# A change to a kernel

A Trainium2 kernel in Tile. Each change is traced through the code before it is run; then its result is given, and at the end why.

## The inputs

From the reference program:

~~~python
D_MODEL = 1024
BATCH = 1
SEQ = 256
DEPTH = 1
CHUNK = 64
EPS = 1e-6
D_MIX = D_MODEL
D_A = D_MIX // 2
A_HEADS = 4
A_HEAD_DIM = D_A // A_HEADS
GMLP_BLOCK = 128
D_B = D_MIX - D_A
B_HEADS = 4
B_KEY_DIM = D_B // B_HEADS
B_VAL_DIM = D_B // B_HEADS
D_BK = B_HEADS * B_KEY_DIM
D_BV = B_HEADS * B_VAL_DIM
D_IN = 2 * D_A + 2 * D_BK + 2 * D_BV
N_GROUPS = 4
EXPERTS_PER_GROUP = 8
N_EXPERTS = N_GROUPS * EXPERTS_PER_GROUP
TOP_K_IN_GROUP = 2
D_EXPERT = D_MODEL // 2
MOE_BLOCK = 256
DEPTH_2 = 2
N_MIXERS = 2
N_NSA_LAYERS = (DEPTH_2 + 1) // 2
N_DIFF_LAYERS = DEPTH_2 // 2
HEAD_DIM = 64
ROPE_DIM = HEAD_DIM // 4
ROPE_THETA = 500000.0
NSA_HEADS = D_MODEL // HEAD_DIM
NSA_GROUPS = 4
NSA_HPG = NSA_HEADS // NSA_GROUPS
CMP_BLOCK = 32
CMP_STRIDE = 16
CMP_HIDDEN = 2 * HEAD_DIM
SEL_BLOCK = 64
SEL_TOPK = 16
WINDOW = 512
NSA_Q_CHUNK = 64
NSA_Q_W = NSA_HEADS * HEAD_DIM
NSA_KV_W = NSA_GROUPS * HEAD_DIM
NSA_IN = NSA_Q_W + 6 * NSA_KV_W + 3 * NSA_HEADS
ATT_BLOCK = 128
def setup_inputs(seed=0):
    out = dict(first_inputs(seed))
    for name, value in second_inputs(seed + 1).items():
        if name != "x":
            out[name + "_2"] = value
    return out
def setup_inputs(seed=0):
    import zlib
    import numpy as np
    out = dict(_drawn_inputs(seed))
    spreads = {}
    factors = {'gmlp_v_gain': 2.845,
     'hgrn_lower_bounds': 5.428,
     'b_group_router': 8.0,
     'b_expert_router': 4.302,
     'ln_mix_g_2': 8.0,
     'ln_mlp_g_2': 2.899,
     'b_ada_2': 2.717,
     'nsa_b_gate_2': 8.0,
     'nsa_q_gain_2': 8.0,
     'nsa_k_gain_2': 8.0,
     'nsa_pe_k_2': 8.0,
     'nsa_pe_v_2': 3.435,
     'diff_q_gain_2': 8.0,
     'diff_k_gain_2': 8.0,
     'diff_lk1_2': 3.779,
     'diff_lq2_2': 8.0,
     'diff_lk2_2': 8.0,
     'diff_subln_g_2': 171.012}
    for name, (base, spread) in spreads.items():
        noise = np.random.default_rng([zlib.crc32(name.encode()), seed]).standard_normal(out[name].shape)
        drawn = base * np.exp(spread * noise) if base else spread * noise
        out[name] = __import__('jax').numpy.asarray(drawn.astype(out[name].dtype))
    for name, factor in factors.items():
        out[name] = (out[name] * factor).astype(out[name].dtype)
    return out
~~~

## The kernel

This version passes the check below. Parts that the changes do not touch are left out, as marked.

~~~python
import itertools
import math
from contextlib import ExitStack
import numpy as np
import concourse.bass as bass
import concourse.tile as tile
from concourse import mybir
from concourse.bass import ds
from concourse.masks import make_identity
from concourse._compat import with_exitstack
F32 = mybir.dt.float32
F32R = mybir.dt.float32r
# ... lines 13 to 19 left out
AX = mybir.AxisListType
PSUM = bass.MemoryType.PSUM
P = 128
T = 256
D = 1024
KD = D // P
# ... lines 26 to 32 left out
def block_kernel(ctx: ExitStack, tc: tile.TileContext, A: dict, out: bass.AP):
    nc = tc.nc
    const = ctx.enter_context(tc.tile_pool(name="const", bufs=1, reuse_waits="tile"))
    ring = ctx.enter_context(tc.tile_pool(name="ring", bufs=RING))
    acc_pool = ctx.enter_context(tc.tile_pool(name="acc", bufs=4, space=PSUM))
    mm_pool = ctx.enter_context(tc.tile_pool(name="mm", bufs=4, space=PSUM))
    split = ctx.enter_context(tc.tile_pool(name="split", bufs=3, reuse_waits="tile"))
    small = ctx.enter_context(tc.tile_pool(name="small", bufs=2, reuse_waits="tile"))
    scratch = ctx.enter_context(tc.tile_pool(name="scratch", bufs=4, reuse_waits="tile"))
    def mm(shape=(P, 512), name="mm"):
        return mm_pool.tile(list(shape), F32, tag="mm", name=name)
    def acc(shape=(P, 512), name="acc"):
        return acc_pool.tile(list(shape), F32, tag="acc", name=name)
    def sc(shape=(P, 512), name="sc"):
        return scratch.tile(list(shape), F32, tag="sc", name=name)
# ... lines 48 to 50 left out
    ident = const.tile([P, P], F32, name="ident")
# ... lines 52 to 58 left out
    def vec_group(items):
# ... lines 60 to 72 left out
        vcols.append(const.tile([P, P], F32, name=f"cols{g}"))
        vused.append(n)
    def vec_columns(g):
        ps = mm(name="vcps")
# ... lines 77 to 103 left out
    def halves(t):
        c = t.shape[2]
        n = max(1, 1024 // c)
        got = []
        for k0 in range(0, t.shape[1], n):
            v = t[:, k0 : min(k0 + n, t.shape[1]), :]
            w = v.shape[1] * c
            hi = split.tile([P, 1024], F32R, tag="whi", name="whi")[:, :w].rearrange("p (k c) -> p k c", c=c)
            lo = split.tile([P, 1024], F32R, tag="wlo", name="wlo")[:, :w].rearrange("p (k c) -> p k c", c=c)
# ... lines 113 to 119 left out
    ada_at = [0, 0, 0.0]
# ... lines 121 to 129 left out
    def ada_tiles(behind=None):
        ada_close()
        v, q, _ = ada_at
# ... lines 133 to 135 left out
        ps = mm(name="adaps")[:, :T]
# ... lines 137 to 153 left out
        nc.vector.tensor_tensor(ada_acc, ada_acc, ps, op=ALU.add)
# ... lines 155 to 171 left out
    def ada_half(behind=None):
        for _ in ada_tiles(behind):
            pass
# ... lines 175 to 179 left out
    def ada_vector(acc):
        ada_close()
        v, q, _ = ada_at
# ... lines 183 to 186 left out
        for kk in range(2):
# ... lines 188 to 192 left out
        ada_at[1] = q + 1
# ... lines 194 to 261 left out
    def norm_chunk(k, r, gain, bias=None):
# ... lines 263 to 273 left out
    def normed(r, gain, bias=None):
        for k in range(KD):
            norm_chunk(k, r, gain, bias)
    def transposed(src, sink, pairs=range(KD // 2)):
        for kk in pairs:
            ps = mm((P, 2, T), name="tps")
            for j in range(2):
                k = 2 * kk + j
                for m in range(2):
                    nc.tensor.transpose(ps[:, j, m * P : (m + 1) * P], src[m][:, k * P : (k + 1) * P], ident)
            sink(kk, ps)
# ... lines 285 to 291 left out
    def proj_T_steps(w, c0, outs, n=512):
# ... lines 293 to 306 left out
    def proj_T(w, c0, outs, n=512):
        for _ in proj_T_steps(w, c0, outs, n):
            pass
    def proj_steps(w, c0, outs, n=512):
        for k0, t in colblock(w, c0, n):
            for k1, hi, lo in halves(t):
                for kk in range(hi.shape[1]):
                    k = k0 + k1 + kk
                    for m in range(2):
                        for i, (a, b) in enumerate(passes((hi, lo), (hT_hi, hT_lo))):
                            nc.tensor.matmul(
                                outs[m],
                                b[:, k, m * P : (m + 1) * P],
                                a[:, kk, :],
                                start=(k == 0 and i == 0),
                                stop=(k == KD - 1 and i == 2),
                            )
                    yield
    def proj(w, c0, outs, n=512):
        for _ in proj_steps(w, c0, outs, n):
            pass
    def rows(w, r0, outs, acts, a0, first, after=None):
# ... lines 329 to 351 left out
    def add_pair(pr, bank, gate=None):
# ... lines 353 to 362 left out
    def closing(banks, gate=None, st=None, each=None):
# ... lines 364 to 377 left out
    def steps(gen, n):
        for _ in range(n):
            if next(gen, 0) is None:
                chains.tick()
    def split_out(parts, kk, ps, scale=None):
        hi, lo = (t[:, kk : kk + ps.shape[1], :] for t in parts)
# ... lines 384 to 389 left out
    def out_early(w, r0, got, gate=None):
# ... lines 391 to 411 left out
    def out_late(w, r0, got, gate=None, st=None, each=None):
# ... lines 413 to 416 left out
    class Chains:
        def __init__(self):
            self.live = []
        def add(self, gen, wait=0):
            self.live.append([wait, gen])
        def tick(self, n=1):
            for c in list(self.live):
                c[0] -= n
                while c[0] <= 0:
                    got = next(c[1], None)
                    if got is None:
                        self.live.remove(c)
                        break
                    c[0] += got
# ... lines 431 to 433 left out
    chains = Chains()
    ready = set()
    def need(what):
        while what not in ready:
            assert chains.live
            chains.tick()
    def ticking(steps, n=1):
        for _ in steps:
            chains.tick(n)
    wr = const.tile([P, KD, 36], F32, name="wr")
    brt = const.tile([P, 36], F32, name="brt")
    with tc.tile_pool(name="pa", bufs=1, reuse_waits="tile") as pa:
        def pt(name, shape=(P, 4, T), tag=None, dt=F32):
# ... lines 447 to 543 left out
        def hgrn():
# ... lines 545 to 565 left out
            br = pt("br", (P, 16, 64), "f")
# ... lines 567 to 633 left out
            outs = []
# ... lines 635 to 695 left out
        ps = mm((P, 4, P), name="wsps")
# ... lines 697 to 723 left out
        for n, _ in enumerate(proj_steps(w_in, 0, ups)):
# ... lines 725 to 775 left out
    with (
        tc.tile_pool(name="more", bufs=MORE, reuse_waits="tile") as more,
        tc.tile_pool(name="pb", bufs=1, reuse_waits="tile") as pb,
        tc.tile_pool(name="pe", bufs=2, reuse_waits="tile") as pe,
    ):
        def bt(name, shape, dt=F32, tag=None):
# ... lines 782 to 843 left out
        def natural(h, behind=None):
            s = slice(h * 512, (h + 1) * 512)
            for m in range(2):
                ps = route[h][m]
                hi = y_hi[:, m, s]
# ... lines 849 to 853 left out
                else:
                    with tc.issue_after(behind.ins):
                        nc.vector.scalar_tensor_tensor(
                            y_lo[:, m, s], ps, r2[:, m : m + 1], hi.bitcast(F32), op0=ALU.mult, op1=ALU.subtract
                        )
        natural(0)
        for _ in range(2):
            ada_half([route["last"]])
# ... lines 862 to 869 left out
        nc.gpsimd.tensor_tensor(gex, lgg[:, :, 0:4], gtop[:, :, 0:1].to_broadcast([P, 2, 4]), op=ALU.subtract)
        nc.scalar.activation(gex, gex, AF.Exp)
        ex2 = bt("ex2", (P, 2, 1))
        nc.gpsimd.tensor_tensor(ex2, etop[:, :, 1:2], etop[:, :, 0:1], op=ALU.subtract)
        nc.scalar.activation(ex2, ex2, AF.Exp)
        def token_weights():
            gsum = bt("gsum", (P, 2, 1))
            with tc.issue_after(first_hot[0].ins):
                nc.vector.tensor_reduce(gsum, gex, axis=AX.X, op=ALU.add)
# ... lines 879 to 881 left out
            nc.vector.reciprocal(w1, den)
# ... lines 883 to 889 left out
            nc.vector.tensor_reduce(rmx, rank, axis=AX.XY, op=ALU.max)
            rps = mm(name="rps")
            nc.tensor.transpose(rps[0:1, 0:P], rmx, ident)
            rtop = bt("rtop", (1, 1))
            nc.vector.tensor_reduce(rtop, rps[0:1, 0:P], axis=AX.X, op=ALU.max)
# ... lines 895 to 898 left out
        tiles = {}
        rings = itertools.cycle([ring] * 2 + [more] * MORE + [ring] * (RING - 2))
        def load_expert(e, part):
            if part == "d" and e == NE - 1:
                v = wd_all[e].rearrange("(k p) c -> p k c", p=P)
                tiles[e, part] = [load(v[:, :, i : i + 512], 512, next(rings)) for i in (0, 512)]
            elif part == "d":
                v = wd_all[e].rearrange("(k p) c -> p k c", p=P)
                tiles[e, part] = [load(v[:, i : i + 2, :], D, next(rings)) for i in (0, 2)]
            else:
                v = (wg_all if part == "g" else wu_all)[e].rearrange("(k p) c -> p k c", p=P)
                tiles[e, part] = [load(v[:, i : i + 4, :], 512, next(rings)) for i in (0, 4)]
# ... lines 911 to 913 left out
        order.append((NE - 1, "d"))
# ... lines 915 to 917 left out
        def past_slots():
            rv = nc.values_load(rint[0:1, 0:1], min_val=0, max_val=T)
            with tc.If(rv > SLOTS):
                rb2 = mm(name="rbps")
                spread(r2, rb2[:, 0:T])
                n2T = [sc((P, 2, T), name="n2T") for _ in range(4)]
                for k in range(KD):
# ... lines 925 to 935 left out
                with tc.For_i(0, NE, 1) as ei:
                    wps = mm(name="owps")
                    for m in range(2):
                        nc.tensor.matmul(
                            wps[:, m * P : (m + 1) * P],
                            over[:, m, 0:1].to_broadcast([P, P]),
                            ident,
# ... lines 943 to 948 left out
                    for part in range(2):
                        wgt = [split.tile([P, 1024], F32R, tag="whi", name="og").bitcast(F32) for _ in range(2)]
                        wut = [split.tile([P, 1024], F32R, tag="wlo", name="ou").bitcast(F32) for _ in range(2)]
# ... lines 952 to 959 left out
                        for f in range(2):
                            gp = mm((P, 2, T), name="ogp")
                            for s, w in enumerate((wgt, wut)):
                                for k in range(KD):
                                    nc.tensor.matmul(
                                        gp[:, s, :],
# ... lines 966 to 968 left out
                                        stop=(k == KD - 1),
                                    )
                            o = oh[:, 2 * part + f, :]
                            nc.scalar.activation(o, gp[:, 0, :], AF.Silu)
                            nc.vector.tensor_tensor(o, o, gp[:, 1, :], op=ALU.mult)
                            nc.vector.tensor_tensor(o, o, wrow, op=ALU.mult)
                    for half in range(2):
                        wdt = []
                        for i in range(2):
# ... lines 978 to 985 left out
                            wdt.append(t)
# ... lines 987 to 1003 left out
        sums = [acc((P, 2, T), name="sums") for _ in range(4)]
# ... lines 1005 to 1008 left out
        def gather(q4):
            hot = pe.tile([P, 2, 4, SLOTS], F32R, tag="hot", name="hot", bufs=1)
# ... lines 1011 to 1017 left out
            if q4 == 0:
                natural(1, one_hot)
                first_hot.append(one_hot)
            xg = pe.tile([P, KD, 4 * SLOTS], F32, tag="xg", name="xg")
            for kk in range(KD // 2):
# ... lines 1023 to 1036 left out
                for j in range(2):
# ... lines 1038 to 1040 left out
                    else:
                        nc.scalar.activation(xg[:, k, :], ps[:, j, :], AF.Copy, scale=g2[:, k : k + 1])
            gathered[q4] = xg
            return hot
        def weigh(q4, hot):
            hw = pe.tile([P, 2, 4, SLOTS], F32, tag="hw", name="hw", bufs=1)
# ... lines 1047 to 1052 left out
            for pr in range(2):
                ps = mm((P, 2, 256), name="wps")
                for m in range(2):
                    nc.tensor.transpose(
                        ps[:, 0, m * P : (m + 1) * P],
                        hw[:, m, 2 * pr : 2 * pr + 2, :].rearrange("p e s -> p (e s)"),
                        ident,
                    )
                sw = pe.tile([P, T], F32, tag="sw", name="sw", bufs=4)
                nc.vector.tensor_copy(sw, ps[:, 0, :])
                weighted[2 * q4 + pr] = sw
        def gate_up(e):
# ... lines 1065 to 1067 left out
            gt, ut = tiles.pop((e, "g")), tiles.pop((e, "u"))
            for s, w in enumerate((gt, ut)):
                for k in range(KD):
                    for j in range(2):
                        nc.tensor.matmul(
# ... lines 1073 to 1076 left out
                            stop=(k == KD - 1 and s == 1),
# ... lines 1078 to 1082 left out
        def hidden_T(h):
            ps = mm((P, 2, 256), name="htps")
            for c in range(2):
                nc.tensor.transpose(ps[:, 0, c * P : (c + 1) * P], h[:, c * P : (c + 1) * P], ident)
            hT = pe.tile([P, 2, P], F32, tag="hT", name="hT")
            nc.scalar.copy(hT, ps[:, 0, :].rearrange("p (c t) -> p c t", c=2))
            return hT
        def down_proj(e, h):
            hT = hidden_T(h)
            dt = tiles.pop((e, "d"))
# ... lines 1093 to 1104 left out
            if e2 == 0:
                ysb[e // 2] = pe.tile([P, D], F32, tag="ysb", name="ysb")
            t = ysb[e // 2]
            nc.vector.tensor_copy(t[e2 * 64 : e2 * 64 + 64, 0:512], dps[0:64, :])
            nc.scalar.copy(t[e2 * 64 : e2 * 64 + 64, 512:1024], dps[64:128, :])
        def combine(pr, after=None, chunks=range(KD)):
# ... lines 1111 to 1122 left out
        def last_expert(h, after):
            hT = hidden_T(h)
            t = ysb[NE // 2 - 1]
            for half, w in enumerate(tiles.pop((NE - 1, "d"))):
# ... lines 1127 to 1139 left out
                done = nc.scalar.copy(t[64:128, c0 + 256 : c0 + 512], dps[64:128, 0:256])
                held["first"] = {"act": done}
# ... lines 1142 to 1147 left out
        for e in range(NE + 1):
# ... lines 1149 to 1166 left out
            if e == 8:
                with ExitStack() as es:
                    for ins in (silu, prod, loaded[-1]):
                        es.enter_context(tc.issue_after(ins.ins))
                    def kt_(name, shape, dt=F32):
                        return const.tile(list(shape), dt, name=name)
                    identb = kt_("identb", (P, P), BF16)
                    nc.vector.tensor_copy(identb, ident)
                    cmask = kt_("cmask", (P, 2, P), BF16)
                    nc.gpsimd.memset(cmask, 0.0)
                    for i in range(2):
                        nc.gpsimd.affine_select(
                            cmask[:, i, :], cmask[:, i, :], pattern=[[-1, P]], compare_op=ALU.is_ge, fill=NEG, base=0, channel_multiplier=1
# ... lines 1180 to 1207 left out
                    def rope_tables(name, gain):
                        g = sc((P, 16), name="rg")
                        nc.sync.dma_start(g, gain[:, 0:16].to_broadcast([P, 16]))
# ... lines 1211 to 1221 left out
                    scale = 0.125
                    nkg = A["nsa_k_gain_2"][0]
                    rt_q = rope_tables("q", A["nsa_q_gain_2"])
                    rt_ks = rope_tables("ks", nkg[1:2, :])
                    rt_kw = rope_tables("kw", nkg[2:3, :])
# ... lines 1227 to 1235 left out
                    for i in (0, 3):
                        nc.vector.tensor_scalar(gains[:, i : i + 1], gains[:, i : i + 1], scale, None, op0=ALU.mult)
                    g_q, g_ks, g_kw, g_dq, g_dk = (gains[:, i : i + 1] for i in range(5))
# ... lines 1239 to 1265 left out
                    for i, nme in enumerate(("lq1", "lk1", "lq2", "lk2")):
# ... lines 1267 to 1271 left out
                    nc.vector.tensor_reduce(ls, lp, axis=AX.X, op=ALU.add)
                    nc.scalar.activation(ls, ls, AF.Exp)
                    nlam = kt_("nlam", (P, 1))
                    nc.vector.tensor_tensor(nlam, ls[:, 1:2], ls[:, 0:1], op=ALU.subtract)
# ... lines 1276 to 1278 left out
                    bgate = kt_("bgate", (P, 48))
                    nc.sync.dma_start(bgate, A["nsa_b_gate_2"].to_broadcast([P, 48]))
                    fin = col("fin")
                    finsq = kt_("finsq", (P, KD, 2))
# ... lines 1283 to 1285 left out
        last_expert(prev, closing(sums, st=st))
    pc = ctx.enter_context(tc.tile_pool(name="pc", bufs=1, reuse_waits="tile"))
    pw = ctx.enter_context(tc.tile_pool(name="pw", bufs=4, reuse_waits="tile"))
    rate[0] = 0.0
    def ct(name, shape, dt=F32, tag=None, **kw):
        return pc.tile(list(shape), dt, name=name, tag=tag or name, **kw)
    def n8(name, dt=F32):
        return pc.tile([P, 2048], dt, tag="n8", name=name, bufs=2)
    def modulation(lay, part, ln):
        v = 6 * lay + part
        ada_until(v + 2)
        a = small.tile([P, KD], F32, tag="moda", name="moda")
# ... lines 1298 to 1302 left out
    def head_norm(ps, n, dst):
# ... lines 1304 to 1307 left out
        nc.vector.tensor_reduce(ss[:, :n], sq[:, : n * 64].rearrange("p (h d) -> p h d", d=64), axis=AX.X, op=ALU.add)
# ... lines 1309 to 1320 left out
    def heads_T(src, dst, gain, more=None):
        def sink(kk, ps):
            d = dst[:, 2 * kk : 2 * kk + 2, :]
            if more is not None:
                nc.vector.tensor_scalar(d, ps, gain, more, op0=ALU.mult, op1=ALU.mult)
            elif kk % 2:
                nc.vector.tensor_scalar(d, ps, gain, None, op0=ALU.mult)
            else:
                nc.scalar.activation(d, ps, AF.Copy, scale=gain)
        transposed([src[:, m] for m in range(2)], sink, range(dst.shape[1] // 2))
    def scores(q_t, k_t):
        ps = mm(name="scores")
        nc.tensor.matmul(ps[:, 0:256], q_t[:, P:T], k_t, start=True, stop=False)
        nc.tensor.matmul(ps[:, 256:384], q_t[:, 0:P], k_t[:, 0:P], start=False, stop=False)
        nc.tensor.matmul(ps[:, P : 3 * P], identb, cmask.rearrange("p a b -> p (a b)"), start=False, stop=True)
# ... lines 1336 to 1362 stand in the diff
        for j in range(9):
            rate[0] = 0.0
            if j < 8:
                hp = [mm((P, 2, T), name="hp") for _ in range(2)]
                proj_T(w_i, j * 512, hp)
                both = n8("hid", F32R).rearrange("p (a k t) -> p a k t", a=2, k=4)
                for i in range(2):
                    r = sc((P, 2, T), name="relu")
                    nc.scalar.activation(r, hp[i], AF.Relu)
                    hi = both[:, 0, 2 * i : 2 * i + 2, :]
                    nc.scalar.activation(hi, r, AF.Square)
                    nc.vector.tensor_tensor(r, r, r, op=ALU.mult)
                    nc.vector.tensor_tensor(both[:, 1, 2 * i : 2 * i + 2, :], r, hi.bitcast(F32), op=ALU.subtract)
                if ada_at[0] < vectors:
                    ada_vector(ada_sum)
            if pend is not None:
# ... lines 1379 to 1381 left out
                for c in (0, 2):
                    if c == 2 and ada_at[0] < vectors:
                        ada_vector(ada_sum)
# ... lines 1385 to 1387 left out
    gain, bias = modulation(0, 0, col("lnx", 0, 8))
    nc.vector.tensor_tensor(gain, gain, fin, op=ALU.mult)
    means = small.tile([P, 2, 2], F32, name="means", tag="means")
    roots = small.tile([P, 2, 2], F32, name="roots", tag="roots")
    nc.vector.tensor_scalar(means[:, 0, :], st.ps[:, :, 0], 1.0 / D, EPS, op0=ALU.mult, op1=ALU.add)
    nc.vector.tensor_scalar(means[:, 1, :], st.ps[:, :, 1], 1.0 / D, None, op0=ALU.mult)
    mean = nc.vector.scalar_tensor_tensor(
        means[:, 1, :], means[:, 0, :], EPS, means[:, 1, :], op0=ALU.mult, op1=ALU.add
    )
    root = nc.gpsimd.tensor_tensor(roots[:, 1, :], means[:, 1, :], mhalf[:, 0:2], op=ALU.pow)
    with tc.issue_after(root.ins):
        nc.gpsimd.tensor_tensor(roots[:, 0, :], means[:, 0, :], mhalf[:, 0:2], op=ALU.pow)
    hold(dve=mean)
    both = mm((P, 2, T), name="rbps")
# ... lines 1402 to 1408 stand in the diff
        for m in range(2):
            head_norm(qp[m], 8, qn[:, m])
        yield 5
        flat = qn.rearrange("p m h d -> p m (h d)")
        qcTs[i] = ct("qcT", (P, 4, T))
        heads_T(flat, qcTs[i], col("qg"), scale)
# ... lines 1415 to 1431 stand in the diff
            for j in range(2):
                for m in range(2):
                    nc.tensor.transpose(
                        ps[:, j, m * P : (m + 1) * P],
# ... lines 1436 to 1442 stand in the diff
    def blocks(ps):
        kcv = ct("kcv", (P, 2, 512), tag="qcT")
        for m in range(2):
            nc.scalar.copy(kcv[:, m, :], ps[m])
        yield 2
        zp = n8("zp").rearrange("p (s g t) -> p s g t", s=2, g=4)
        for s in range(2):
            for gp in range(2):
                ps = mm(name="zps")
                for m in range(2):
                    nc.tensor.transpose(
                        ps[:, m * P : (m + 1) * P], kcv[:, m, s * 256 + gp * P : s * 256 + (gp + 1) * P], ident
                    )
                for j in range(2):
                    r = slice(j * 64, (j + 1) * 64)
                    nc.scalar.copy(zp[0:64, s, 2 * gp + j, :], ps[r, 0:T])
                    nc.vector.tensor_copy(zp[64:128, s, 2 * gp + j, 0 : T - 1], ps[r, 1:T])
                yield 1
        hid = []
        wt1 = [load(A[w1][0].rearrange("(k p) c -> p k c", p=P), P) for w1 in ("nsa_w_ck1_2", "nsa_w_cv1_2")]
        for s, pe_n in enumerate(("pek", "pev")):
# ... lines 1464 to 1473 left out
            yield 4
# ... lines 1475 to 1479 left out
            ex = ct("cex", (P, 60))
            nc.scalar.activation(ex, hp[:, 0:60], AF.Exp, scale=-1.0)
            nc.vector.tensor_scalar(ex, ex, 1.0, None, op0=ALU.add)
            nc.vector.reciprocal(ex, ex)
            h = ct(f"chid{s}", (P, 4, 16))
# ... lines 1485 to 1491 left out
            hid.append(h)
        yield 1
        cps = mm(name="kcps")
        nc.tensor.matmul(cps[0:64, 0:64], hid[0].rearrange("p g c -> p (g c)"), w2[:, 0, :], start=True, stop=True)
        csq = ct("csq", (64, 64), tag="pcm")
        css = ct("css", (64, 1))
        nc.scalar.activation(csq, cps[0:64, 0:64], AF.Square, accum_out=css)
        cr = ct("cr", (64, 1))
        nc.vector.tensor_scalar(css, css, 1.0 / 64, EPS, op0=ALU.mult, op1=ALU.add)
        nc.gpsimd.tensor_tensor(cr, css, mhalf[0:64, 0:1], op=ALU.pow)
        kcn = ct("kcn", (64, 2, 64), tag="pcm")
        for b in range(2):
            nc.vector.tensor_scalar(kcn[:, b, :], cps[0:64, 0:64], cr, None, op0=ALU.mult)
        yield 2
        kct_ps = mm(name="kctps")
        nc.tensor.transpose(kct_ps[:, 0:64], kcn.rearrange("p b d -> p (b d)"), ident[0:64, 0:64])
        kct = ct("kct", (P, 4, 16))
# ... lines 1509 to 1513 left out
        for t in range(2):
            rep = ct("crep", (P, 2, 4, 16), tag="pcm")
# ... lines 1516 to 1525 left out
    pcT = ct("pcT", (P, 2, T))
    def compressed(t):
# ... lines 1528 to 1537 left out
        pcm = ct("pcm", (P, 2, 8, 16))
        cmx = ct("cmx", (P, 2, 8, 1))
        nc.vector.tensor_tensor(pcm, csp, bm, op=ALU.mult)
        nc.vector.tensor_tensor(pcm, pcm, bneg[:, :, None, :].to_broadcast([P, 2, 8, 16]), op=ALU.add)
        nc.vector.tensor_reduce(cmx, pcm, axis=AX.X, op=ALU.max)
        nc.vector.tensor_tensor(pcm, pcm, cmx.to_broadcast([P, 2, 8, 16]), op=ALU.subtract)
        nc.scalar.activation(pcm, pcm, AF.Exp)
        nc.vector.tensor_reduce(cmx, pcm, axis=AX.X, op=ALU.add)
        nc.vector.reciprocal(cmx, cmx)
        for m in range(2):
            g = gate[:, 8 * t : 8 * t + 8, 0, m : m + 1]
            nc.vector.tensor_tensor(cmx[:, m], cmx[:, m], g, op=ALU.mult)
        nc.vector.tensor_tensor(pcm, pcm, bm, op=ALU.mult)
        nc.vector.tensor_tensor(pcm, pcm, cmx.to_broadcast([P, 2, 8, 16]), op=ALU.mult)
        yield 4
        ps = mm((P, 2, T), name="pcps")
        for m in range(2):
            nc.tensor.transpose(ps[:, 0, m * P : (m + 1) * P], pcm[:, m].rearrange("p h c -> p (h c)"), ident)
        nc.scalar.copy(pcT[:, t, :], ps[:, 0, :])
        ready.add(("pc", t))
    def compressed_branch(ps):
        yield from blocks(ps)
        for t in range(2):
# ... lines 1561 to 1637 stand in the diff
            nc.tensor.matmul(o, heads, pcT[:, i // 4, :], start=False, stop=True)
            split_out(out_parts(i), i % 4, o[:, None, :])
            ready.add(("po", i))
    def attention(units, probs, outs, tail, work):
        units = list(units)
        got = {}
        for j in range(len(units) + 2):
# ... lines 1645 to 1652 stand in the diff
        def early():
            for i in range(n):
                need((name, i))
            return oT[0]
        def late(c):
            for i in range((4 + c) * n // 4, (6 + c) * n // 4):
                need((name, i))
            return oT[1]
        return early, late
    def second_queries():
        qp = [acc(name="qp") for _ in range(2)]
        yield from proj_steps(w_n, 512, qp)
        chains.add(queries(1, qp))
        yield
    w_o = A["nsa_w_out_2"][0]
    second = second_queries()
# ... lines 1669 to 1682 stand in the diff
    st = Stats()
    out_late(w_o, 512, late, mods[2], st)
    modulated(st, 0, 3, col("lnm", 0, 8))
    st = Stats()
# ... lines 1687 to 1696 stand in the diff
        for m in range(2):
            head_norm(ps[m], 8, n[:, m])
        rope(n, tabs, 8)
        yield 8
        heads_T(n.rearrange("p m h d -> p m (h d)"), dst[i], gain)
        ready.add((name, i))
    def dproj(i):
        for c0, tabs, gain, dst, name in ((1024, rt_dk, g_dk, dkT, "dk"), (0, rt_dq, g_dq, dqTs, "dq")):
            ps = [acc(name="dps") for _ in range(2)]
            yield from proj_steps(w_d, c0 + i * 512, ps)
            chains.add(dheads(ps, i, tabs, gain, dst, name))
        ps = [acc(name="dps") for _ in range(2)]
        yield from proj_steps(w_d, 2048 + i * 512, ps)
        for m in range(2):
            nc.scalar.copy(dv[:, m, i * 512 : (i + 1) * 512], ps[m])
        ready.add(("dv", i))
    def diff_probs(h):
        nm = pw.tile([P, 2, 2], F32, tag="nm", name="dnm")
        s = pw.tile([P, 2, 2], F32, tag="sm", name="dsm")
        need(("dk", h // 4))
        need(("dq", h // 4))
        ps = []
        for c in range(2):
            r = slice(c * 64, (c + 1) * 64)
            ps.append(exps(scores(dqT[r, h, :], dkT[h // 4][r, h % 4, :]), nm[:, c], s[:, c]))
        nc.vector.reciprocal(s[:, 1, :], s[:, 1, :])
        nc.vector.scalar_tensor_tensor(s[:, 1, :], s[:, 1, :], nlam, s[:, 0, :], op0=ALU.mult, op1=ALU.mult)
        if h % 2 == 0:
            deps[h // 2] = pw.tile([P, 2, 2], F32, tag="deps", name="deps")
        nc.vector.scalar_tensor_tensor(
            deps[h // 2][:, h % 2, :], s[:, 0, :], EPS, s[:, 0, :], op0=ALU.mult, op1=ALU.mult
        )
        for j, a, z in BLOCKS:
            nc.vector.scalar_tensor_tensor(
                ps[0][:, a:z], ps[1][:, a:z], s[:, 1, j : j + 1], ps[0][:, a:z], op0=ALU.mult, op1=ALU.add
            )
        return ps[0]
    dob = {}
# ... lines 1735 to 1741 stand in the diff
        o = dob[h // 2]
        vc = slice(h * P, (h + 1) * P)
        nc.tensor.matmul(o[:, j, 0, :], pt[:, 0:P], dv[:, 0, vc], start=(j == 0), stop=False)
        nc.tensor.matmul(o[:, j, 1, :], pt[:, P:T], dv[:, 0, vc], start=False, stop=False)
        nc.tensor.matmul(o[:, j, 1, :], pt[:, T : 3 * P], dv[:, 1, vc], start=False, stop=(j == 1))
    def diff_tail(h):
        if h % 2:
            chains.add(diff_heads(h // 2))
    def diff_heads(i):
        o = dob.pop(i)
        don = ct("don", (P, 2, 2, P), tag=("vblk", "pcT")[i % 2])
# ... lines 1753 to 1755 left out
        nc.vector.tensor_reduce(ss, sq, axis=AX.X, op=ALU.add)
        nc.vector.scalar_tensor_tensor(ss, ss, 1.0 / P, deps.pop(i), op0=ALU.mult, op1=ALU.add)
# ... lines 1758 to 1760 left out
        yield 4
        parts = out_parts(2 * i)
        ps = mm((P, 2, T), name="tps")
        for j in range(2):
            for m in range(2):
                nc.tensor.transpose(ps[:, j, m * P : (m + 1) * P], don[:, j, m, :], ident)
        split_out(parts, 2 * i % 4, ps, subg)
        ready.add(("do", i))
    w_o = A["diff_w_out_2"][0]
    second = dproj(1)
# ... lines 1771 to 1777 stand in the diff
            steps(first, (1, 1, 2, 2)[j - 6])
    rate[0] = 0.0
    ticking(dproj(0))
    attention([(h,) for h in range(8)], diff_probs, diff_out, diff_tail, work)
    steps(first, 99)
    ada_until(11)
    rate[0] = 0.0
    st = Stats()
    out_late(w_o, 512, late, mods[8], st)
    modulated(st, 1, 3, col("lnm", 8, 8))
    def result(pr):
        ps = mm((P, 2, 2, P), name="fin")
        for m in range(2):
            for j in range(2):
                nc.tensor.transpose(ps[:, m, j, :], res[:, 2 * pr + j, m * P : (m + 1) * P], ident)
        o = sc((P, 2, 2 * P), name="fout")
        nc.scalar.copy(o, ps.rearrange("p m j c -> p m (j c)"))
# ... lines 1795 to 1807 left out
_OUT = (1, T, D)
def kernel(**inputs):
    import concourse.bacc as bacc
    from concourse.bass_utils import run_bass_kernel_spmd
    nc = bacc.Bacc("TRN2", target_bir_lowering=False, num_devices=1, dynamic_dma_scratch_size=1024)
    arrays, args = {}, {}
    for name in _INS:
        a = np.ascontiguousarray(inputs[name])
        arrays[f"in_{name}_dram"] = a
        args[name] = nc.dram_tensor(
            f"in_{name}_dram", a.shape, mybir.dt.from_np(a.dtype), kind="ExternalInput"
# ... lines 1819 to 1824 left out
~~~

## The check

Each version is built for the chip and then run in the instruction-level simulator with its race detector on. The run must end, and the outputs must be finite and agree with the reference within bounds. A version can fail by a data race, a semaphore race, a deadlock, NaN or inf, wrong values, a read of memory that it has not written, or a refusal by the build. The simulator fills memory that was never written with NaN and refuses most reads of bytes that still belong to an earlier tile. Tile gives a tile its slot at its first write; tiles of one tag take their slots in the order in which the code first writes them, while other ready work may be reordered; a deadlock over slots is found when the kernel is built.

## Change 1, to the kernel above

~~~diff
--- before.py
+++ after.py
@@ -1336,27 +1336,25 @@
         return ps
     BLOCKS = ((1, 0, 256), (0, 256, 384))
     def exps(ps, nm, s):
-        p = pw.tile([P, 384], F32, tag="p", name="p")
+        p = pw.tile([P, 512], F32, tag="p", name="p")[:, 0:384]
         for i, a, z in BLOCKS:
             nc.vector.tensor_reduce(nm[:, i : i + 1], ps[:, a:z], axis=AX.X, op=ALU.max, negate=True)
         for i, a, z in BLOCKS:
             nc.scalar.activation(p[:, a:z], ps[:, a:z], AF.Exp, bias=nm[:, i : i + 1], accum_out=s[:, i : i + 1])
         return p
-    def weights_T(p, i):
+    def weights_T(p):
         ps = mm(name="ptps")
         nc.tensor.transpose(ps[:, 0:P], p[:, 256:384], ident)
         nc.tensor.transpose(ps[:, P : 2 * P], p[:, 0:P], ident)
         nc.tensor.transpose(ps[:, 2 * P : 3 * P], p[:, P : 2 * P], ident)
-        t = pw.tile([P, 384], F32, tag="pt", name="pt", bufs=2)
-        if i % 2:
-            nc.scalar.copy(t, ps[:, 0:384])
-        else:
-            nc.vector.tensor_copy(t, ps[:, 0:384])
+        t = pw.tile([P, 512], F32, tag="pt", name="pt", bufs=2)[:, 0:384]
+        nc.scalar.copy(t, ps[:, 0:384])
         return t
     def mlp(lay, close, vectors=0):
-        ada_sum = ct("adasum", (P, D))
-        if vectors and ada_at[1]:
-            ada_half()
+        if vectors:
+            ada_sum = ct("adasum", (P, D), tag="klo")
+            if ada_at[1]:
+                ada_half()
         w_i, w_o = A["w_mlp_in_2"][lay], A["w_mlp_out_2"][lay]
         banks = [acc((P, 2, T), name="mlp") for _ in range(4)]
         pend = None
@@ -1402,7 +1400,7 @@
     spread(roots[:, 1, :], both[:, 0, :])
     normed(both[:, 0, :], gain, bias)
     w_n = A["nsa_w_in_2"][0]
-    qrT = ct("qrT", (P, KD, T), tag="t8")
+    q2 = ct("q2", (P, 16, T), F32R, tag="t16")
     qcTs = {}
     def queries(i, qp):
         qn = ct("qn", (P, 2, 8, 64), tag=f"on{i}")
@@ -1415,17 +1413,27 @@
         ready.add(("qc", i))
         rope(qn, rt_q, 8)
         yield 4
-        heads_T(flat, qrT[:, 4 * i : 4 * i + 4, :], g_q)
-        ready.add(("qr", i))
-    kvb = ct("kvb", (P, 3072))
-    kT = [kvb[:, 1024 * br : 1024 * (br + 1)].rearrange("p (g t) -> p g t", g=4) for br in range(2)]
-    vv = [kvb[:, 2048 + 512 * br : 2560 + 512 * br].rearrange("p (m c) -> p m c", m=2) for br in range(2)]
+        def sink(kk, ps):
+            for b in range(2):
+                hi, lo = (slice(64 * r, 64 * r + 64) for r in (b, 1 - b))
+                q = q2[:, 8 * i + 4 * kk + b : 8 * i + 4 * kk + b + 3 : 2, :]
+                nc.scalar.activation(q[hi], ps[hi], AF.Copy, scale=g_q[hi, :])
+                nc.vector.scalar_tensor_tensor(
+                    q[lo], ps[hi], g_q[hi, :], q[hi].bitcast(F32), op0=ALU.mult, op1=ALU.subtract
+                )
+            for n in range(2):
+                ready.add(("qr", 4 * i + 2 * kk + n))
+        transposed([flat[:, m] for m in range(2)], sink, range(2))
+    k_hi = ct("k_hi", (P, 4, 2, T), F32R, tag="kv8")
+    k_lo = ct("k_lo", (P, 4, 2, T), F32R, tag="klo")
+    vvb = ct("vv", (P, 2, 2, 256), tag="kv4")
+    vv = [vvb[:, br] for br in range(2)]
     def keys(br, ps, tabs, gain):
         kr = n8("kr").rearrange("p (m g b d) -> p m g b d", m=2, g=4, b=4)
         for m in range(2):
             head_norm(ps[m], 4, kr[:, m, :, 0, :])
         rope(kr[:, :, :, 0, :], tabs, 4)
-        nc.vector.tensor_copy(kr[:, :, :, 1, :], kr[:, :, :, 0, :])
+        nc.scalar.copy(kr[:, :, :, 1, :], kr[:, :, :, 0, :])
         yield 5
         for gp in range(2):
             ps = mm((P, 2, T), name="ktps")
@@ -1436,7 +1444,11 @@
                         kr[:, m, 2 * gp + j, 0:2, :].rearrange("p b d -> p (b d)"),
                         ident,
                     )
-            nc.scalar.activation(kT[br][:, 2 * gp : 2 * gp + 2, :], ps, AF.Copy, scale=gain)
+            hi = k_hi[:, 2 * gp : 2 * gp + 2, br, :]
+            nc.scalar.activation(hi, ps, AF.Copy, scale=gain)
+            nc.vector.scalar_tensor_tensor(
+                k_lo[:, 2 * gp : 2 * gp + 2, br, :], ps, gain, hi.bitcast(F32), op0=ALU.mult, op1=ALU.subtract
+            )
         ready.add(("k", br))
     kblk = ct("kblk", (P, 4, 2, 16))
     vblk = ct("vblk", (P, 2, 8, 64))
@@ -1561,77 +1573,118 @@
             while ("qc", t) not in ready or "gate" not in ready:
                 yield 1
             yield from compressed(t)
-    kv = [acc(name="kcv") for _ in range(2)]
-    for n, _ in enumerate(proj_steps(w_n, 1024, kv)):
+    gate = ct("gate", (P, 16, 3, 2))
+    def block_kcv():
+        kv = [acc(name="kcv") for _ in range(2)]
+        yield from proj_steps(w_n, 1024, kv)
+        chains.add(compressed_branch(kv))
+    def block_q():
+        qp = [acc(name="qp") for _ in range(2)]
+        yield from proj_steps(w_n, 0, qp)
+        chains.add(queries(0, qp))
+    def block_kv():
+        kv = [acc(name="kv") for _ in range(2)]
+        yield from proj_steps(w_n, 1536, kv)
+        for m in range(2):
+            nc.scalar.copy(vv[0][:, m, :], kv[m][:, 256:512])
+        chains.add(keys(0, kv, rt_ks, g_ks))
+    def block_k():
+        kv = [acc(name="kv") for _ in range(2)]
+        yield from proj_steps(w_n, 2048, [t[:, :256] for t in kv], 256)
+        chains.add(keys(1, kv, rt_kw, g_kw))
+    def block_v():
+        vw = [acc(name="vw") for _ in range(2)]
+        yield from proj_steps(w_n, 2304, [t[:, :304] for t in vw], 304)
+        glog = ct("glog", (P, 2, 48))
+        for m in range(2):
+            nc.scalar.copy(vv[1][:, m, :], vw[m][:, 0:256])
+            nc.vector.tensor_tensor(glog[:, m, :], vw[m][:, 256:304], bgate, op=ALU.add)
+        nc.scalar.activation(glog, glog, AF.Exp, scale=-1.0)
+        nc.vector.tensor_scalar(glog, glog, 1.0, None, op0=ALU.add)
+        for m in range(2):
+            nc.vector.reciprocal(gate[:, :, :, m], glog[:, m, :].rearrange("p (h b) -> p h b", b=3))
+        ready.add("gate")
+    first = block_kcv()
+    for n, _ in enumerate(first):
         if n == 2:
             spread(roots[:, 0, :], both[:, 1, :])
     for k in range(KD):
         nc.vector.scalar_tensor_tensor(
             res[:, k, :], res[:, k, :], fin[:, k : k + 1], both[:, 1, :], op0=ALU.mult, op1=ALU.mult
         )
-    chains.add(compressed_branch(kv))
     rate[0] = 0.0
-    qp = [acc(name="qp") for _ in range(2)]
-    ticking(proj_steps(w_n, 0, qp))
-    chains.add(queries(0, qp))
-    kv = [acc(name="kv") for _ in range(2)]
-    ticking(proj_steps(w_n, 1536, kv))
-    for m in range(2):
-        nc.scalar.copy(vv[0][:, m, :], kv[m][:, 256:512])
-    chains.add(keys(0, kv, rt_ks, g_ks))
-    kv = [acc(name="kv") for _ in range(2)]
-    ticking(proj_steps(w_n, 2048, [t[:, :256] for t in kv], 256), 0.5)
-    chains.add(keys(1, kv, rt_kw, g_kw))
-    vw = [acc(name="vw") for _ in range(2)]
-    ticking(proj_steps(w_n, 2304, [t[:, :304] for t in vw], 304), 0.6)
-    glog = ct("glog", (P, 2, 48))
-    for m in range(2):
-        nc.scalar.copy(vv[1][:, m, :], vw[m][:, 0:256])
-        nc.vector.tensor_tensor(glog[:, m, :], vw[m][:, 256:304], bgate, op=ALU.add)
-    nc.scalar.activation(glog, glog, AF.Exp, scale=-1.0)
-    nc.vector.tensor_scalar(glog, glog, 1.0, None, op0=ALU.add)
-    gate = ct("gate", (P, 16, 3, 2))
-    for m in range(2):
-        nc.vector.reciprocal(gate[:, :, :, m], glog[:, m, :].rearrange("p (h b) -> p h b", b=3))
-    ready.add("gate")
+    for block, n in ((block_q, 1), (block_kv, 1), (block_k, 0.5), (block_v, 0.6)):
+        ticking(block(), n)
     state = {}
     oT = {}
-    def pair_probs(i, br):
-        need(("qr", i // 4))
-        need(("k", br))
-        nm = pw.tile([P, 2, 2], F32, tag="nm", name="nm")
+    def pair_probs(i, m):
+        need(("qr", i))
+        need(("k", 0))
+        need(("k", 1))
+        nm = pw.tile([P, 4], F32, tag="nm", name="nm")
         s = pw.tile([P, 2, 2], F32, tag="sm", name="sm")
-        halves = [slice(b * 64, (b + 1) * 64) for b in range(2)]
-        ps = [exps(scores(qrT[r, i, :], kT[br][r, i // 2, :]), nm[:, b], s[:, b]) for b, r in enumerate(halves)]
-        return ps, s
+        n = (m + 1) * P
+        q = slice(m * P, n)
+        g = i // 2
+        p = []
+        for b in range(2):
+            if m == 1 or b == 0:
+                ps = mm((P, 4 - 2 * m, n), name="scores")
+                p.append(pw.tile([P, 512], F32, tag="p", name="p").rearrange("p (a k) -> p a k", k=n))
+            v = ps if m == 1 else ps[:, 2 * b : 2 * b + 2, :]
+            h = 2 * i + b
+            nc.tensor.matmul(v, q2[:, h, q], k_hi[:, g, :, 0:n], start=(m == 1 or b == 0), stop=False)
+            nc.tensor.matmul(v, q2[64 * b : 64 * b + 64, h, q], k_lo[64 * b : 64 * b + 64, g, :, 0:n], start=False, stop=False)
+            nc.tensor.matmul(v[:, :, m * P : n], identb, cmask, start=False, stop=(m == 1 or b == 1))
+            if m == 0 and b == 0:
+                continue
+            a0 = 2 * b * m
+            nc.vector.tensor_reduce(nm[:, a0 : 2 * b + 2], ps, axis=AX.X, op=ALU.max, negate=True)
+            for a in range(a0, 2 * b + 2):
+                nc.scalar.activation(
+                    p[-1][:, a - a0, :], ps[:, a - a0, :], AF.Exp, bias=nm[:, a : a + 1],
+                    accum_out=s[:, a // 2, a % 2 : a % 2 + 1],
+                )
+        p = [t[:, a, :] for t in p for a in range(t.shape[1])]
+        return p, s
     def out_parts(i):
         if i % 4 == 0:
             v = n8("oT", F32R).rearrange("p (a k t) -> p a k t", a=2, k=4)
             oT[i // 4] = (v[:, 0], v[:, 1])
         return oT[i // 4]
-    def pair_out(i, br, got):
-        ps, s = got
-        if br == 0:
+    def pair_out(i, m, got):
+        p, s = got
+        if m == 1:
             state[i] = acc((P, T), name="opair")
-        o = state[i]
+        o = state[i][:, m * P : (m + 1) * P]
         c = slice((i // 2) * 64, (i // 2 + 1) * 64)
         nc.vector.reciprocal(s, s)
-        nc.vector.tensor_tensor(s, s, gate[:, 2 * i : 2 * i + 2, 1 + br, :], op=ALU.mult)
-        for b, p in enumerate(ps):
-            for m, a, z in BLOCKS:
-                nc.vector.tensor_scalar(p[:, a:z], p[:, a:z], s[:, b, m : m + 1], None, op0=ALU.mult)
-        pts = [weights_T(p, n) for n, p in enumerate(ps)]
-        for k, q in ((0, slice(0, T)), (1, slice(P, T))):
-            for b, pt in enumerate(pts):
-                nc.tensor.matmul(
-                    o[b * 64 : (b + 1) * 64, q],
-                    vv[br][:, k, c],
-                    pt[:, (0, T)[k] : (T, 3 * P)[k]],
-                    start=(br == 0 and k == 0),
-                    stop=False,
-                )
-    def pair_tail(i, br):
-        if br == 1:
+        nc.vector.tensor_tensor(s, s, gate[:, 2 * i : 2 * i + 2, 1:3, m], op=ALU.mult)
+        for a in range(4):
+            nc.vector.tensor_scalar(p[a], p[a], s[:, a // 2, a % 2 : a % 2 + 1], None, op0=ALU.mult)
+        blocks = [(a, k) for a in range(4) for k in range(m + 1)]
+        pts = {}
+        for n in range(0, len(blocks), 4):
+            ps = mm((P, 4, P), name="ptps")
+            for x, (a, k) in enumerate(blocks[n : n + 4]):
+                nc.tensor.transpose(ps[:, x, :], p[a][:, k * P : (k + 1) * P], ident)
+            t = pw.tile([P, 4, P], F32, tag="pt", name="pt", bufs=2)
+            nc.scalar.copy(t, ps)
+            for x, key in enumerate(blocks[n : n + 4]):
+                pts[key] = t[:, x, :]
+        yield
+        for br in range(2):
+            for k in range(m + 1):
+                for b in range(2):
+                    nc.tensor.matmul(
+                        o[b * 64 : (b + 1) * 64, :],
+                        vv[br][:, k, c],
+                        pts[2 * b + br, k],
+                        start=(m == 1 and br == 0 and k == 0),
+                        stop=False,
+                    )
+    def pair_tail(i, m):
+        if m == 0:
             need(("pc", i // 4))
             o = state.pop(i)
             heads = vblk[:, i // 4, 2 * (i % 4) : 2 * (i % 4) + 2, :].rearrange("p h d -> p (h d)")
@@ -1645,8 +1698,11 @@
             if j < len(units):
                 got[j] = probs(*units[j])
             if 0 <= j - 1 < len(units):
-                outs(*units[j - 1], got.pop(j - 1))
+                o = outs(*units[j - 1], got.pop(j - 1))
+                next(o)
             work(j)
+            if 0 <= j - 1 < len(units):
+                next(o, None)
             if 0 <= j - 2 < len(units):
                 tail(*units[j - 2])
     def got(name, n):
@@ -1669,14 +1725,14 @@
     early, late = got("po", 4)
     first = out_early(w_o, 0, early, mods[2])
     def work(j):
-        chains.tick(2)
-        if j < 5:
-            steps(second, 2)
+        chains.tick(3)
+        if 1 <= j < 5:
+            steps(second, 3)
         elif j >= 10:
             steps(first, 1)
-        if 3 <= j < 9:
+        if 4 <= j < 11:
             ada_half()
-    attention([(i, br) for i in range(8) for br in range(2)], pair_probs, pair_out, pair_tail, work)
+    attention([(i, m) for i in range(8) for m in (1, 0)], pair_probs, pair_out, pair_tail, work)
     steps(first, 99)
     ada_until(5)
     rate[0] = 0.0
@@ -1687,10 +1743,9 @@
     mlp(0, lambda banks: closing(banks, mods[5], st), 10)
     modulated(st, 1, 0, col("lnx", 8, 8))
     w_d = A["diff_w_in_2"][0]
-    dqT = ct("dqT", (P, KD, T), tag="t8")
-    dvk = ct("dvk", (P, 3072), tag="kvb")
-    dv = dvk[:, :2048].rearrange("p (m d) -> p m d", m=2)
-    dkT = [dvk[:, 2048:3072].rearrange("p (k t) -> p k t", k=4), ct("dkT1", (P, 4, T), tag="qcT")]
+    dqT = ct("dqT", (P, KD, T), tag="t16")
+    dv = ct("dv", (P, 2, D), tag="kv8")
+    dkT = [ct("dkT0", (P, 4, T), tag="kv4"), ct("dkT1", (P, 4, T), tag="qcT")]
     dqTs = [dqT[:, 0:4, :], dqT[:, 4:8, :]]
     def dheads(ps, i, tabs, gain, dst, name):
         n = ct("qn", (P, 2, 8, 64), tag=f"on{i}")
@@ -1735,7 +1790,8 @@
     deps = {}
     def diff_out(h, p):
         assert ("dv", h // 4) in ready
-        pt = weights_T(p, h)
+        pt = weights_T(p)
+        yield
         j = h % 2
         if j == 0:
             dob[h // 2] = acc((P, 2, 2, P), name="dob")
@@ -1771,7 +1827,7 @@
     early, late = got("do", 2)
     first = out_early(w_o, 0, early, mods[8])
     def work(j):
-        chains.tick(2)
+        chains.tick(1)
         if j < 4:
             steps(second, 7)
         elif j >= 6:
~~~

### Trace

1. Hunks in order.
- a. `exps`/`weights_T`: tags "p", "pt" widened to [P,512]; the copy always on ScalarE. `mlp`: `ada_sum` only if `vectors`, tag "klo".
- b. `qrT` becomes `q2` (P,16,T) F32R, tag "t16".
- c. `queries` gets a hi/lo `sink`; new tiles `k_hi` ("kv8"), `k_lo` ("klo"), `vv` ("kv4"); the `kr` copy moves to ScalarE.
- d. `keys` writes `k_hi`, `k_lo`.
- e. Projections become generators; `gate` created early; `pair_probs`, `pair_out`, `pair_tail` go by (i, m); tags "mm", "acc", "p", "nm", "sm", "pt".
- f. `attention` runs `outs` in two phases.
- g. NSA `work` pacing; unit order m=1 then m=0.
- h. `dqT` "t16", `dv` "kv8", `dkT0` "kv4".
- i. `diff_out` yields; diff `work` ticks 1.

2. SBUF, bytes per partition. Removed: t8 8192, kvb 12288, adasum 4096 = 24576. Added: t16 16384, kv8 8192, klo 8192, kv4 4096 (dkT0 is 4·256·4) = 36864. Pool pc grows 12288. Pool pw: "p" 4×512 more, "pt" 2×512 more = 3072. Growth is 15360 bytes. RING and the `ring` tile sizes are left out, so the total cannot be formed.

3. `sink` indices. i=0, kk=0, b=0: slice 0:3:2 gives heads 0, 2. b=1: 1:4:2 gives 1, 3. Last, i=1, kk=1, b=1: 13:16:2 gives 13, 15, in bounds. Chunk j of `ps` holds head 2k on partitions 0:64 and 2k+1 on 64:128, so `ps[hi]` matches. `q[hi]` takes the high part, `q[lo]` the residue; all 128 partitions of all 16 heads are written.

4. Is the `scalar_tensor_tensor` legal? SBUF inputs `g_q[hi, :]` and `q[hi]` both start at 64b, which meets the equal-start rule that the Trainium skill, "VectorE: DVE Perf Modes", gives for this instruction. One tensor input is in PSUM. The output starts on the other half; the printed `tensor_copy(zp[64:128, ...], ps[r, 1:T])` with r=0:64 shows a 64-partition shift from PSUM into SBUF on this engine. In `keys` all operands start at partition 0.

5. Score arithmetic. `kr[..., 0:2, :]` holds the key twice, so `k_hi` carries the same 64 dims on both halves. First matmul, 128 rows: q_hi·k_hi + q_lo·k_hi. Second: partitions 64b hold q_hi, times `k_lo`. Only lo·lo is dropped. Group `g = i // 2` for heads 2i, 2i+1 is h//4: i=0 gives 0, i=7 gives 3.

6. PSUM flags. m=1: `ps` (P,2,256), 512 columns, a fresh bank per b, `start=True`. m=0: (P,4,128); b=0 starts and clears the bank's bits, b=1 writes columns 256:512 with clear bits and overwrites, then adds. The mask goes to `v[:, :, m*P:n]`, shape (P,2,128), equal to `cmask`: the diagonal block for both branches. With T=256, WINDOW 512 and four selectable blocks, causal is the only mask needed.

7. Row tiles. The matmul `q2[64 * b : 64 * b + 64, h, q]` against `k_lo[64 * b : 64 * b + 64, ...]` has 64 contraction rows starting at partition 0 for b=0 and 64 for b=1, so these are two row tiles of one tiling mode. The Trainium skill, "PSUM — Partial Sum Buffer", states that writes from different row tiles must not reach one bank at the same time and that software has to synchronise them. For m=1 the line `if m == 1 or b == 0: ps = mm(...)` gives each b its own tile, hence its own bank. For m=0 it allocates only at b=0. Unit (0,0), j=1, then issues into one bank:
- full-array, columns 0:256, start;
- rows 0:64, columns 0:256;
- mask, full-array;
- full-array, columns 256:512;
- rows 64:128, columns 256:512;
- mask.
After b=0, `if m == 0 and b == 0: continue` skips the reduce and the activations, so no other engine touches `ps` between them. Tile gives two TensorE writes to one tile queue order only. Do the two full-array matmuls in between separate the row tiles? They are engine instructions without a wait; matmuls start and finish in program order, but nothing here makes the rows-64:128 write wait on a completion signal of the rows-0:64 write. Both write all four quadrants of the bank; disjoint columns do not help. The old code called `scores` once per half, each with its own `mm(name="scores")`, and `diff_probs` still does. This is an unsynchronised same-bank pair from different row tiles, present in all eight m=0 units.

8. Indices of `nm`, `s`, `p`. m=1: b=0 a0=0, a=0,1; b=1 a0=2, a=2,3. m=0, b=1: a0=0, a=0..3 over four rows. Flattened `p[a]` has a=2b+br in both cases; `gate[:, 2i:2i+2, 1:3, m]` is (head, branch), matching `s[:, a//2, a%2]`. All four entries are written before `reciprocal(s, s)`.

9. `pair_out`. m=1 first: `start` on br=0, k=0 for both b; b=0 writes partitions 0:64, b=1 64:128, separate quadrants, so neither clears the other. m=0 writes columns 0:128 with bits cleared by those starts: overwrite, then add. `pair_tail` at m=0 adds over all 256 columns. Sums are right.

10. Slots. "pt" has 2: m=1 takes two tiles, m=0 one, and the matmuls after `yield` read them before the next unit's copies in code order. "p" has 4: units j and j−1 hold 2+1 = 3. "klo": `ada_sum` is first written in `mlp`, after the last `k_lo` read; `mlp(1, ...)` uses it only under `ada_at[0] < vectors`. "kv8", "kv4", "t16" pass to diff tiles after NSA ends. For "acc": `second` starts at j=1 with `qp` ×2 beside `opair` 0; j=2 adds `opair` 1, total 4; `opair` 0 is freed by the tail at j=3, before `opair` 2 at j=3's successor phase or just around it: unit (2,1) has index 4, so its `outs` runs at j=5. It fits.

11. Pacing. `second` yields 8+1 times; 3 steps at j=1,2,3 reach `chains.add(queries(1, qp))` at j=3, before `need(("qr", 4))` at j=8. Diff: `dproj(1)` has 24 yields, 28 steps at j<4 reach `ready.add(("dv", 1))` before `diff_out(4)` at j=5. `need` drives the slower chains; the body of `out_early` is left out.

12. Weighing. Values, indices and slot orders close on the printed lines; SBUF growth of 15360 bytes cannot be summed. The fault the printed lines show is step 7: row tiles 0:64 and 64:128 writing one "scores" bank in every m=0 unit with no wait between them, first met at unit (0,0). The forecast is a PSUM bank conflict flagged as a race, with some chance that the intervening full-array matmuls count as ordering.

Verdict before the run: it fails with a data race (chance of passing: 36 in 100).

### Result

The version failed with a data race.

~~~text
PsumBankConflict: PSUM bank conflict (core 0): PE WRITE(scores_5289) and the earlier PE WRITE(scores_5289) both use PSUM bank 4, partitions 0-31, and nothing orders them: the earlier instruction is PE instruction #2946 and engine PE is only synchronized with PE instructions through #2913. PSUM collision: two Tensor Engine matmuls from different row tiles (stationary operands at SBUF partitions 0 and 64, tiling mode 64x128) write the same PSUM bank quadrant (partitions 0-127 and 0-127) without ordering. The PE array runs different row tiles of one tiling mode concurrently; on trn2 this is NRT error 1004 (PSUM_COLLISION) at 4 or more fp32 columns per matmul and silently wrong sums at 1-2 columns.
Prior Instruction I-5292 :  PE Matmult out=[dt.float32@scores_5289_set:[[512, 128], [1, 256]]] in=[dt.float32r@k_lo_4618_set:[[2048, 64], [256, 2], [1, 128]], dt.float32r@q2_4616_set:[[4096, 64], [1, 128]]] start_tensor_calc=False stop_tensor_calc=False tile_size=(64, 128) tile_position=(0, 0) 
Current Instruction I-5295 :  PE Matmult out=[dt.float32@scores_5289_set+256:[[512, 128], [1, 256]]] in=[dt.float32r@k_lo_4618_set+131072:[[2048, 64], [256, 2], [1, 128]], dt.float32r@q2_4616_set+262400:[[4096, 64], [1, 128]]] start_tensor_calc=False stop_tensor_calc=False tile_size=(64, 128) tile_position=(64, 0) 
~~~

## Trying a fix

Step 7 found this fault. I-5292 is its rows-0:64 `k_lo` matmul, tile_position (0, 0), and I-5295 the rows-64:128 one, (64, 0), at column offset 256 of `scores_5289`. Both use bank 4, and PE is synchronized only through #2913, before #2946. Each head needs its own bank.

~~~diff
--- before.py
+++ after.py
@@ -1629,19 +1629,16 @@
         p = []
         for b in range(2):
+            ps = mm((P, 2, n), name="scores")
             if m == 1 or b == 0:
-                ps = mm((P, 4 - 2 * m, n), name="scores")
                 p.append(pw.tile([P, 512], F32, tag="p", name="p").rearrange("p (a k) -> p a k", k=n))
-            v = ps if m == 1 else ps[:, 2 * b : 2 * b + 2, :]
             h = 2 * i + b
-            nc.tensor.matmul(v, q2[:, h, q], k_hi[:, g, :, 0:n], start=(m == 1 or b == 0), stop=False)
-            nc.tensor.matmul(v, q2[64 * b : 64 * b + 64, h, q], k_lo[64 * b : 64 * b + 64, g, :, 0:n], start=False, stop=False)
-            nc.tensor.matmul(v[:, :, m * P : n], identb, cmask, start=False, stop=(m == 1 or b == 1))
-            if m == 0 and b == 0:
-                continue
-            a0 = 2 * b * m
-            nc.vector.tensor_reduce(nm[:, a0 : 2 * b + 2], ps, axis=AX.X, op=ALU.max, negate=True)
-            for a in range(a0, 2 * b + 2):
+            nc.tensor.matmul(ps, q2[:, h, q], k_hi[:, g, :, 0:n], start=True, stop=False)
+            nc.tensor.matmul(ps, q2[64 * b : 64 * b + 64, h, q], k_lo[64 * b : 64 * b + 64, g, :, 0:n], start=False, stop=False)
+            nc.tensor.matmul(ps[:, :, m * P : n], identb, cmask, start=False, stop=True)
+            a0 = 2 * b
+            nc.vector.tensor_reduce(nm[:, a0 : a0 + 2], ps, axis=AX.X, op=ALU.max, negate=True)
+            for a in range(a0, a0 + 2):
                 nc.scalar.activation(
-                    p[-1][:, a - a0, :], ps[:, a - a0, :], AF.Exp, bias=nm[:, a : a + 1],
+                    p[-1][:, a - a0 * m, :], ps[:, a - a0, :], AF.Exp, bias=nm[:, a : a + 1],
                     accum_out=s[:, a // 2, a % 2 : a % 2 + 1],
                 )
~~~

Each head now starts and ends its group in its own "scores" tile, so row tiles 0 and 64 never share a live bank. An m=0 unit takes two of the four "mm" slots, as an m=1 unit already does, and still one "p" tile, at indices 0 to 3. SBUF does not grow. The remaining risk is a later fault, in slots, pacing or the diff half, that the first stop hid; the left-out bodies keep that open. Chance of passing: 76 in 100.

The patched version passed the check.

The pass confirms the cure: each head writes a "scores" tile of its own. "Each head needs its own bank" is too strong, since a wait between the two writes would also do. It gives up the shared bank of an m=0 unit, with its single reduce over four rows, for a second "mm" tile; the rest of the change stays. `diff_probs` already takes a tile per half. The patched version was not run on a chip.

## Why change 1 failed

The rule comes from the message and from the Trainium skill, "PSUM — Partial Sum Buffer": different row tiles must not write one bank quadrant at once, and software must order them. The earlier `scores` took a fresh `mm` tile per half, which protected it. A real overlap on trn2 gives error 1004 at this width; whether these two overlap across two full-array matmuls is not run.

The trace in hindsight. Step 7 decided it. The result settles its doubt for the checker: the two full-array matmuls in between do not count as ordering. It also shows the version built, which closes step 2's SBUF sum that rested on left-out sizes.

Step 10 is false in "j=2 adds `opair` 1, total 4"; its tail of `opair` 0 at j=3 and its `outs` of unit (2,1) at j=5 are right. `opair` 0 is first written at j=1, `opair` 1 at j=3, and there its matmuls precede the tail of `opair` 0. The peak is still 4 with `qp`. Step 11 left the body of `out_early` open; the patched version's pass shows that neither slots nor pacing hid a second fault.

To carry over. When a change lets several matmuls write one PSUM bank, check the start partition and row count of each one's operands and the output partitions that it writes.
